# A change to a kernel

A Trainium2 kernel in Tile for eight cores. Each change is traced through the code before it is run; then its result is given, and at the end why.

## The inputs

From the reference program:

~~~python
D_MODEL = 1024
BATCH = 1
SEQ = 1024
DEPTH = 1
ATT_HEADS = 8
ATT_QK_DIM = 64
ATT_V_DIM = 2 * ATT_QK_DIM
ATT_QK_WIDTH = ATT_HEADS * 2 * ATT_QK_DIM
ATT_WIDTH = ATT_HEADS * ATT_V_DIM
Q_BLOCK = 128
REL_BUCKETS = 32
REL_MAX_DIST = 128
SSM_INNER = 2 * D_MODEL
SSM_HEAD_DIM = 64
SSM_HEADS = SSM_INNER // SSM_HEAD_DIM
SSM_GROUPS = 8
SSM_HEADS_PER_GROUP = SSM_HEADS // SSM_GROUPS
SSM_STATE = 128
SSM_CONV = 4
SSM_CHUNK = 256
SSM_CONV_DIM = SSM_INNER + 2 * SSM_GROUPS * SSM_STATE
N_BRANCH = 2
EPS = 1e-6
SPLITS = (ATT_QK_WIDTH, ATT_QK_WIDTH, ATT_WIDTH, ATT_WIDTH,
          SSM_INNER, SSM_CONV_DIM, SSM_HEADS, N_BRANCH * D_MODEL)
D_IN_PROJ = sum(SPLITS)
SPLIT_IDX = [int(v) for v in np.cumsum(SPLITS)[:-1]]
kernel_name = "hybrid_diffattn_mamba2_gated_parallel"
~~~

The reference program's inputs, by name, type and shape, before any split over the cores:

~~~text
x: bfloat16 [1, 1024, 1024]
g_pre: bfloat16 [1, 1024]
w_in: bfloat16 [1, 1024, 12320]
att_lambda_q1: bfloat16 [1, 64]
att_lambda_k1: bfloat16 [1, 64]
att_lambda_q2: bfloat16 [1, 64]
att_lambda_k2: bfloat16 [1, 64]
att_subln_g: bfloat16 [1, 128]
rel_bias: bfloat16 [32, 8]
conv_w: bfloat16 [1, 4, 4096]
conv_b: bfloat16 [1, 4096]
dt_bias: bfloat16 [1, 32]
a_log: bfloat16 [1, 32]
d_skip: bfloat16 [1, 32]
ssm_norm_g: bfloat16 [1, 2048]
w_att_proj: bfloat16 [1, 1024, 1024]
w_ssm_proj: bfloat16 [1, 2048, 1024]
w_out: bfloat16 [1, 1024, 1024]
g_post: bfloat16 [1, 1024]
~~~

## The kernel

This version passes the check below.

~~~python
import math
import ml_dtypes
import numpy as np
import concourse.bass as bass
from concourse import mybir
from concourse.libnrt import PhysicalAddress, logical_to_physical_core_id
from concourse.replica_groups import get_dma_mask_from_physical
BF = mybir.dt.bfloat16
F32 = mybir.dt.float32
AF = mybir.ActivationFunctionType
OP = mybir.AluOpType
AX = mybir.AxisListType
GROUPS = [list(range(8))]
EPS = 1e-6
NEG = -1e30
P = 128
LAMBDA_INIT = 0.8 - 0.6 * math.exp(-0.3 * 0)
OFF_Q, OFF_K, OFF_V, OFF_G = 0, 1024, 2048, 3072
OFF_Z, OFF_XS, OFF_B, OFF_C = 4096, 6144, 8192, 9216
OFF_DT, OFF_M = 10240, 10272
def input_shard_spec():
    return {}
def _bucket(n):
    nf = np.maximum(n, 1).astype(np.float32)
    large = 16 + (np.log(nf / np.float32(16)) / np.float32(math.log(8.0)) * np.float32(16)).astype(np.int32)
    large = np.minimum(large, 31)
    return np.where(n < 16, n, large)
def _constants():
    i = np.arange(P)
    ident = np.eye(P)
    flip = np.eye(P)[::-1]
    cbm = np.where(i[None, :] >= i[:, None], 0.25, 0.0)
    ones = np.ones((P, P))
    packed = np.concatenate([ident, flip, cbm, ones], axis=1)
    tri = np.where(i[None, :] >= i[:, None], 1.0, 0.0)
    packed32 = np.concatenate([tri, np.ones((P, P))], axis=1)
    m = np.arange(384)
    dist = 255 - m
    oh = np.zeros((33, 384))
    ok = dist >= 0
    b = _bucket(np.maximum(dist, 0))
    oh[b[ok], m[ok]] = 1.0
    oh[31, ok] -= 1.0
    oh[32, ~ok] = NEG
    return (
        packed.astype(np.float32).astype(ml_dtypes.bfloat16),
        packed32.astype(np.float32),
        oh.astype(np.float32).astype(ml_dtypes.bfloat16),
    )
def _routes(arm):
    me = arm.logical % 8
    base = arm.logical - me
    res = []
    for r in range(8):
        phys = logical_to_physical_core_id(base + r, arm.node_id_4)
        res.append((PhysicalAddress.from_phys(phys), get_dma_mask_from_physical(int(arm) % 128, phys)))
    return me, res
def _send0(tc, cc, every, mine, sems, entry):
    for arm in tc.SwitchCoreId([mybir.EngineType.Pool], n=128):
        me, routes = _routes(arm)
        if me:
            pa, mask = routes[0]
            cc.remote_dma_fused([bass.RemoteDMATransfer(
                dma_engine_mask=mask,
                src=mine,
                dst=bass.Dst(every[:, me, :], rid=pa.rid, pnc=pa.pnc, write_sem=sems[me - 1].sem),
            )])
        else:
            if entry:
                cc.wait_entry_barrier(synchronizes=entry)
            for r in range(1, 8):
                cc.wait_inc(sems[r - 1], bin(routes[r][1]).count("1"), acquire=[every[:, r, :]])
def kernel(tc, ins, outs):
    nc = tc.nc
    ins = {k: v[:] for k, v in ins.items()}
    pid = nc.partition_id()
    V, S, G, T = nc.vector, nc.scalar, nc.gpsimd, nc.tensor
    cbf_np, cf_np, oh_np = _constants()
    cbf_d = nc.inline_tensor(cbf_np, name="cbf")
    cf_d = nc.inline_tensor(cf_np, name="cf")
    oh_d = nc.inline_tensor(oh_np, name="oh")
    gvec_d = nc.dram_tensor("gvec", [1, 384], BF)
    seen_d = nc.dram_tensor("seen", [1, 64], BF)
    acs_d = nc.dram_tensor("acsrows", [32, P], F32)
    x = ins["x"][0]
    w_in = ins["w_in"][0]
    out = outs[0][0]
    with (
        tc.sbuf_pool(name="cst", bufs=1) as cst,
        tc.sbuf_pool(name="wk", bufs=2) as wk,
        tc.psum_pool(name="ps", bufs=3) as ps,
        tc.psum_pool(name="ps1", bufs=1) as ps1,
        tc.psum_pool(name="ps4", bufs=3) as ps4,
    ):
        def mm(name="mm"):
            return ps.tile([P, 512], F32, name=name, tag="mm")
        def sm(shape, dt=F32, name="sm"):
            return ps1.tile(shape, dt, name=name, tag="sm")
        def tp(shape, dt=BF, name="tp"):
            return ps1.tile(shape, dt, name=name, tag="tp")
        with tc.block(schedule_with_timeline_sim=True):
            order = tc.manual_schedule(engines={mybir.EngineType.SP, mybir.EngineType.Pool})
            order.__enter__()
            SP, POOL = mybir.EngineType.SP, mybir.EngineType.Pool
            wr = w_in.rearrange("(k p) n -> p k n", p=P)
            def wslice(off, width):
                return wr[:, :, off:off + 8 * width][:, :, bass.ds(pid * width, width)]
            def crow(ap, off, width):
                return ap[:, off:off + 8 * width][:, bass.ds(pid * width, width)]
            x_sb = cst.tile([P, 8, 1024], BF, name="x_sb", tag="x16")
            gpr = cst.tile([8, P], BF, name="gpr")
            cbf = cst.tile([P, 512], BF, name="cbf")
            ident, flip = cbf[:, 0:128], cbf[:, 128:256]
            cbmask, ones_bf = cbf[:, 256:384], cbf[:, 384:512]
            cf = cst.tile([P, 256], F32, name="cf")
            tri, ones_f = cf[:, 0:128], cf[:, 128:256]
            w_big = cst.tile([P, 8, 1284], BF, name="w_big", tag="w20")
            w_q, w_k, w_vgd = w_big[:, :, 0:128], w_big[:, :, 128:256], w_big[:, :, 256:516]
            w_xbc, w_z = w_big[:, :, 516:1028], w_big[:, :, 1028:1284]
            rows = cst.tile([32, P], BF, name="rows")
            relc = cst.tile([33, 1], BF, name="relc")
            oh = cst.tile([33, 384], BF, name="oh")
            mhalf = cst.tile([P, 8], F32, name="mhalf")
            qz = cst.tile([P, 2, 1024], BF, name="qz", tag="qz4")
            lamv = cst.tile([P, 4, 64], BF, name="lamv")
            brow = cst.tile([P, 12], BF, name="brow")
            cbrow = cst.tile([P, 512], BF, name="cbrow")
            uT = cst.tile([P, 4, 1027], BF, name="uT", tag="u8")
            gsb = cst.tile([1, 384], BF, name="gsb")
            hank = cst.tile([P, 256], BF, name="hank")
            w_m = [cst.tile([P, 8, 1024], BF, name=f"w_m{j}", tag="x16" if j == 0 else "w_m1") for j in range(2)]
            w_ssm = cst.tile([P, 16, 1024], BF, name="w_ssm")
            x_own = cst.tile([64, 2, 1024], BF, name="x_own")
            xr = x.rearrange("(i p) d -> p i d", p=P)
            cw, cb_in = ins["conv_w"][0], ins["conv_b"]
            wtile = wk.tile([P, P], BF, name="wtile", tag="am")
            V.memset(wtile[:], 1.0)
            V.memset(relc[:], 1.0)
            V.memset(rows[:], 0.0)
            V.memset(qz[64:128, 0, :], 0.0)
            V.memset(qz[0:64, 1, :], 0.0)
            V.memset(cbrow[:], 0.0)
            V.memset(uT[:, :, 0:3], 0.0)
            for j in range(2):
                nc.scalar.dma_start(out=x_sb[:, j, :], in_=xr[:, j, :])
            G.memset(mhalf[:], -0.5)
            nc.gpsimd.dma_start(out=relc[0:32, :], in_=ins["rel_bias"][:, bass.ds(pid, 1)])
            nc.gpsimd.dma_start(out=rows[8:12, :], in_=crow(cw, 2048, 128))
            nc.gpsimd.dma_start(out=rows[12:16, :], in_=crow(cw, 3072, 128))
            for blk in range(2):
                nc.gpsimd.dma_start(out=rows[4 * blk:4 * blk + 4, :], in_=crow(cw, 0, 256)[:, blk * P:(blk + 1) * P])
            for j in range(2, 4):
                nc.sync.dma_start(out=x_sb[:, j, :], in_=xr[:, j, :])
            nc.sync.dma_start(out=ident, in_=cbf_d[:, 0:128])
            nc.sync.dma_start(out=oh[:], in_=oh_d[:])
            nc.sync.dma_start(out=gpr[:], in_=ins["g_pre"].rearrange("a (b c) -> (a b) c", c=P))
            nc.sync.dma_start(out=w_q, in_=wslice(OFF_Q, 128))
            nc.sync.dma_start(out=w_k, in_=wslice(OFF_K, 128))
            bank = ps1.tile([P, 512], F32, name="bank", tag="sm")
            warm = bank[:, 0:128]
            for j in range(52):
                T.matmul(warm, wtile[:], wtile[:], start=j == 0, stop=j == 51)
            gp_ps = tp([P, 8])
            T.transpose(gp_ps[:], gpr[:], ident[0:8, 0:8])
            gpre = cst.tile([P, 8], F32, name="gpre")
            V.tensor_copy(gpre[:], gp_ps[:])
            gps = bank[0:1, 0:384]
            T.matmul(gps, relc[:], oh[:], start=True, stop=True)
            S.copy(gsb[:], gps)
            nc.sync.dma_start(out=gvec_d[:], in_=gsb[:])
            nc.sync.dma_start(out=w_vgd[:, :, 0:128], in_=wslice(OFF_V, 128))
            nc.sync.dma_start(out=w_vgd[:, :, 128:256], in_=wslice(OFF_G, 128))
            nc.sync.dma_start(out=w_vgd[:, :, 256:260], in_=wslice(OFF_DT, 4))
            for j in range(2):
                nc.sync.dma_start(out=x_sb[:, 4 + 2 * j:6 + 2 * j, :], in_=xr[:, 4 + 2 * j:6 + 2 * j, :])
            base = gvec_d[:]
            han_ap = bass.AP(base.tensor, base.offset, [[1, P], [1, 256]])
            nc.sync.dma_start(out=hank[:], in_=han_ap)
            nc.sync.dma_start(out=cbf[:, 128:512], in_=cbf_d[:, 128:512])
            for j, nm in enumerate(("dt_bias", "a_log", "d_skip")):
                nc.sync.dma_start(out=brow[:, 4 * j:4 * j + 4], in_=ins[nm][:, bass.ds(pid * 4, 4)].to_broadcast([P, 4]))
            nc.sync.dma_start(out=w_xbc[:, :, 384:512], in_=wslice(OFF_C, 128))
            nc.sync.dma_start(out=w_xbc[:, :, 256:384], in_=wslice(OFF_B, 128))
            nc.sync.dma_start(out=w_xbc[:, :, 0:256], in_=wslice(OFF_XS, 256))
            nc.sync.dma_start(out=cbrow[0:1, 0:256], in_=crow(cb_in, 0, 256))
            nc.sync.dma_start(out=cbrow[0:1, 256:384], in_=crow(cb_in, 2048, 128))
            nc.sync.dma_start(out=cbrow[0:1, 384:512], in_=crow(cb_in, 3072, 128))
            nc.sync.dma_start(out=cf[:], in_=cf_d[:])
            nc.sync.dma_start(out=w_z, in_=wslice(OFF_Z, 256))
            for g in range(2):
                nc.sync.dma_start(out=x_own[:, g, :], in_=x[512 * g:512 * g + 512, :][bass.ds(pid * 64, 64), :])
            for j in range(2):
                nc.sync.dma_start(out=w_m[j][:], in_=wr[:, :, OFF_M + 1024 * j:OFF_M + 1024 * j + 1024])
            xss = cst.tile([P, 8], F32, name="xss")
            xrs = cst.tile([P, 8], F32, name="xrs")
            hT = cst.tile([P, 8, 1024], BF, name="hT", tag="h16")
            kT = cst.tile([P, 1024], BF, name="kT")
            v_sb = cst.tile([P, 8, P], BF, name="v_sb")
            gs = cst.tile([P, 8, P], BF, name="gs")
            dtr = cst.tile([P, 8, 4], F32, name="dtr")
            def norm_half(h):
                tiles = [ps4.tile([P, 2, 512], BF, name="tx", tag="S") for _ in range(3)] + [ps.tile([P, 2, 512], BF, name="tx", tag="mm")]
                for pair in range(2):
                    i0 = 4 * h + 2 * pair
                    junk = wk.tile([P, 1024], BF, name="junk", tag="p0")
                    S.activation(junk[:], x_sb[:, i0, :], AF.Square, accum_out=xss[:, i0:i0 + 1])
                    junk2 = wk.tile([P, 1024], BF, name="junk2", tag="am")
                    if not h and pair:
                        S.activation(junk2[:], x_sb[:, i0 + 1, :], AF.Square, accum_out=xss[:, i0 + 1:i0 + 2])
                    else:
                        V.tensor_tensor_reduce(junk2[:], x_sb[:, i0 + 1, :], x_sb[:, i0 + 1, :], 1.0, 0.0, OP.mult, OP.add, xss[:, i0 + 1:i0 + 2])
                    V.tensor_scalar(xrs[:, i0:i0 + 2], xss[:, i0:i0 + 2], 1.0 / 1024, EPS, OP.mult, OP.add)
                    G.tensor_tensor(xrs[:, i0:i0 + 2], xrs[:, i0:i0 + 2], mhalf[:, 0:2], OP.pow)
                for pair in range(2):
                    i0 = 4 * h + 2 * pair
                    for i in (i0, i0 + 1):
                        xn = wk.tile([P, 1024], BF, name="xn", tag="aT" if pair else "p1")
                        V.tensor_scalar(xn[:], x_sb[:, i, :], xrs[:, i:i + 1], None, OP.mult)
                        c = (i % 4) * P
                        for k in range(8):
                            T.transpose(tiles[k // 2][:, k % 2, c:c + P], xn[:, k * P:(k + 1) * P], ident)
                for k in range(8):
                    dst = hT[:, k, h * 512:h * 512 + 512]
                    if k % 3 == 1:
                        S.activation(dst, tiles[k // 2][:, k % 2, :], AF.Copy, scale=gpre[:, k:k + 1])
                    else:
                        V.tensor_scalar(dst, tiles[k // 2][:, k % 2, :], gpre[:, k:k + 1], None, OP.mult)
            def qk_half(h):
                sl = slice(h * 512, h * 512 + 512)
                pq = mm()
                for k in range(8):
                    T.matmul(pq[:], w_q[:, k, :], hT[:, k, sl], start=k == 0, stop=k == 7)
                V.tensor_scalar(qz[0:64, 0, sl], pq[0:64, :], 0.125, None, OP.mult)
                S.mul(qz[64:128, 1, sl], pq[64:128, :], 0.125)
                pk = mm()
                for k in range(8):
                    T.matmul(pk[:], w_k[:, k, :], hT[:, k, sl], start=k == 0, stop=k == 7)
                S.copy(kT[:, sl], pk[:])
            def vgd(i):
                pv = mm()
                for k in range(8):
                    T.matmul(pv[:, 0:260], hT[:, k, i * P:(i + 1) * P], w_vgd[:, k, :], start=k == 0, stop=k == 7)
                S.copy(v_sb[:, i, :], pv[:, 0:128])
                th = wk.tile([P, P], BF, name="thg")
                S.activation(th[:], pv[:, 128:256], AF.Tanh, scale=0.5)
                V.scalar_tensor_tensor(gs[:, i, :], th[:], 1.0, pv[:, 128:256], OP.add, OP.mult)
                V.tensor_tensor(dtr[:, i, :], pv[:, 256:260], brow[:, 0:4], OP.add)
            hTo = cst.tile([P, 8, 2, 64], BF, name="hTo")
            sendA = cst.tile([P, 8, 3, 64], BF, name="sendA")
            sendB = cst.tile([P, 8, 3, 64], BF, name="sendB")
            recvA = cst.tile([P, 8, 192], BF, name="recvA")
            recvB = cst.tile([P, 8, 192], BF, name="recvB")
            def attend(i):
                n = (i + 1) * P
                pr = []
                st = wk.tile([P, 16], F32, name="st")
                for c in range(2):
                    pc = wk.tile([P, 1024], BF, name=f"p{c}", tag=f"p{c}")
                    sps = []
                    for a in range(0, n, 512):
                        e = min(n, a + 512)
                        lo = max(a, n - 256)
                        sp = ps4.tile([P, 512], F32, name="sp", tag="S")
                        T.matmul(sp[:, 0:e - a], qz[:, c, i * P:(i + 1) * P], kT[:, a:e], start=True, stop=lo >= e)
                        if lo < e:
                            T.matmul(sp[:, lo - a:e - a], flip, hank[:, 256 - n + lo:256 - n + e], start=False, stop=True)
                        j = 2 * len(sps) + c
                        V.tensor_reduce(st[:, j:j + 1], sp[:, 0:e - a], AX.X, OP.max, negate=True)
                        sps.append((sp, a, e))
                    nm = st[:, c:c + 1]
                    if len(sps) == 2:
                        nm = st[:, 4 + c:5 + c]
                        V.tensor_tensor(nm, st[:, c:c + 1], st[:, 2 + c:3 + c], OP.min)
                    for j, (sp, a, e) in enumerate(sps):
                        q = 6 + 2 * j + c
                        S.activation(pc[:, a:e], sp[:, 0:e - a], AF.Exp, bias=nm, accum_out=st[:, q:q + 1])
                    pr.append(pc)
                s0, s1 = st[:, 6:7], st[:, 7:8]
                if n > 512:
                    V.tensor_tensor(st[:, 10:12], st[:, 6:8], st[:, 8:10], OP.add)
                    s0, s1 = st[:, 10:11], st[:, 11:12]
                V.reciprocal(st[:, 12:13], s1)
                V.scalar_tensor_tensor(st[:, 12:13], st[:, 12:13], s0, nlam, OP.mult, OP.mult)
                am = wk.tile([P, 1024], BF, name="am", tag="am")
                for a in range(0, n, 512):
                    e = min(n, a + 512)
                    V.scalar_tensor_tensor(am[:, a:e], pr[1][:, a:e], st[:, 12:13], pr[0][:, a:e], OP.mult, OP.add)
                apx = tp([P, 8, P])
                aT = wk.tile([P, 8, P], BF, name="aT")
                for kb in range(i + 1):
                    T.transpose(apx[:, kb, :], am[:, kb * P:(kb + 1) * P], ident)
                for a in range(0, i + 1, 4):
                    e = min(i + 1, a + 4)
                    S.copy(aT[:, a:e, :], apx[:, a:e, :])
                po = bank[:, 0:128]
                for kb in range(i + 1):
                    T.matmul(po, aT[:, kb, :], v_sb[:, kb, :], start=kb == 0, stop=kb == i)
                osq = wk.tile([P, P], BF, name="osq")
                S.activation(osq[:], po, AF.Square, scale=P ** -0.5, accum_out=st[:, 13:14])
                V.scalar_tensor_tensor(st[:, 14:15], s0, EPS, s0, OP.mult, OP.mult)
                V.tensor_tensor(st[:, 14:15], st[:, 14:15], st[:, 13:14], OP.add)
                G.tensor_tensor(st[:, 15:16], st[:, 14:15], mhalf[:, 0:1], OP.pow)
                og = wk.tile([P, P], BF, name="og")
                V.scalar_tensor_tensor(og[:], po, st[:, 15:16], gs[:, i, :], OP.mult, OP.mult)
                ot = bank[:, 128:192].bitcast(BF)
                T.transpose(ot, og[:], ident)
                od = (sendB if i // 4 else sendA)[:, 2 * (i % 4):2 * (i % 4) + 2, 0, :]
                V.tensor_scalar(od, ot.rearrange("p (a b) -> p a b", a=2), sg[:], None, OP.mult)
            bc = cst.tile([P, 2, 1024], BF, name="bc")
            BT, CT = bc[:, 0, :], bc[:, 1, :]
            btk = cst.tile([P, 8, P], BF, name="btk")
            def xbc_half(h):
                sl = slice(h * 512, h * 512 + 512)
                for blk in (3, 2, 0, 1):
                    pu = mm()
                    for k in range(8):
                        T.matmul(pu[:], w_xbc[:, k, blk * P:(blk + 1) * P], hT[:, k, sl], start=k == 0, stop=k == 7)
                    S.copy(uT[:, blk, 3 + h * 512:3 + h * 512 + 512], pu[:])
                for blk in (3, 2):
                    pc = mm()
                    for tap in range(4):
                        T.matmul(pc[:], diag[:, 4 * blk + tap, :], uT[:, blk, tap + h * 512:tap + h * 512 + 512], start=tap == 0, stop=False)
                    T.matmul(pc[:].rearrange("p (a b) -> p a b", a=4), cbrow[:, blk * P:(blk + 1) * P], ones_bf.unsqueeze(1).to_broadcast([P, 4, P]), start=False, stop=True)
                    th = wk.tile([P, 512], BF, name="thc")
                    S.activation(th[:], pc[:], AF.Tanh, scale=0.5)
                    V.scalar_tensor_tensor(bc[:, blk - 2, sl], th[:], 1.0, pc[:], OP.add, OP.mult)
                bps2 = tp([P, 4, P])
                for i in range(4):
                    T.transpose(bps2[:, i, :], BT[:, (4 * h + i) * P:(4 * h + i + 1) * P], ident)
                S.copy(btk[:, 4 * h:4 * h + 4, :], bps2[:])
            zs = cst.tile([P, 8, 256], BF, name="zs")
            state = cst.tile([P, 4, 64], F32, name="state")
            def bc64(ap):
                return ap.unsqueeze(2).to_broadcast([P, 4, 64])
            def zproj(i):
                pz = mm()
                for k in range(8):
                    T.matmul(pz[:, 0:256], hT[:, k, i * P:(i + 1) * P], w_z[:, k, :], start=k == 0, stop=k == 7)
                th = wk.tile([P, 256], BF, name="thz")
                S.activation(th[:], pz[:, 0:256], AF.Tanh, scale=0.5)
                V.scalar_tensor_tensor(zs[:, i, :], th[:], 1.0, pz[:, 0:256], OP.add, OP.mult)
            stbs = {}
            xdone = {}
            def rowload(i):
                rowb = rowbs[i] = wk.tile([P, 4, P], F32, name="rowb")
                nc.scalar.dma_start(out=rowb[:].rearrange("p a b -> p (a b)"), in_=acs_d[4 * i:4 * i + 4, :].rearrange("(o a) b -> o (a b)", o=1).to_broadcast([P, 512]))
            def xconv(i):
                px = mm()[:, 0:256]
                T.matmul(px, ones_bf, cbrow[:, 0:256], start=True, stop=False)
                for blk in range(2):
                    for tap in range(4):
                        T.matmul(px[:, blk * P:(blk + 1) * P], uT[:, blk, tap + i * P:tap + i * P + P], diag[:, 4 * blk + tap, :], start=False, stop=blk == 1 and tap == 3)
                th = wk.tile([P, 256], BF, name="thx")
                S.activation(th[:], px, AF.Tanh, scale=0.5)
                xs = wk.tile([P, 4, 64], BF, name="xs")
                V.scalar_tensor_tensor(xs[:].rearrange("p a b -> p (a b)"), th[:], 1.0, px, OP.add, OP.mult)
                XE = wk.tile([P, 4, 64], BF, name="XE")
                G.tensor_tensor(XE[:], xs[:], bc64(xe[:, i, :]), OP.mult)
                X = wk.tile([P, 4, 64], BF, name="X")
                G.tensor_tensor(X[:], xs[:], bc64(xw[:, i, :]), OP.mult)
                xdone[i] = xs, XE, X
            def chunk(i):
                xs, XE, X = xdone.pop(i)
                sb = ps4.tile([P, 512], F32, name="sb", tag="S")
                pcb, pst, off = sb[:, 256:384], sb[:, 0:256], sb[:, 256:512]
                tk = slice(i * P, i * P + P)
                T.matmul(pcb, BT[:, tk], CT[:, tk], start=True, stop=True)
                cbt = wk.tile([P, P], BF, name="cbt")
                V.tensor_tensor(cbt[:], pcb, cbmask, OP.mult)
                rowb = rowbs.pop(i)
                G.tensor_tensor(rowb[:], rowb[:], nacs[:, 4 * i:4 * i + 4].unsqueeze(2).to_broadcast([P, 4, P]), OP.add)
                V.tensor_scalar(rowb[:], rowb[:], 0.0, None, OP.min)
                L = wk.tile([P, 4, P], BF, name="L")
                S.activation(L[:], rowb[:], AF.Exp)
                if i < 6:
                    rowload(i + 2)
                if i > 0:
                    ead = wk.tile([P, 4, P], BF, name="ead")
                    idiag(ead[:], ea[:, i, :])
                    T.matmul(off, CT[:, tk], stbs[i - 1][:].rearrange("p a b -> p (a b)"), start=True, stop=True)
                    co = wk.tile([P, 4, 64], BF, name="co")
                    S.copy(co[:].rearrange("p a b -> p (a b)"), off)
                if i < 7:
                    T.matmul(pst, btk[:, i, :], XE[:].rearrange("p a b -> p (a b)"), start=True, stop=True)
                    stf = state[:].rearrange("p a b -> p (a b)")
                    if i == 0:
                        V.tensor_copy(stf, pst)
                    else:
                        G.tensor_tensor(state[:], state[:], bc64(etot[:, i, :]), OP.mult)
                        V.tensor_tensor(stf, stf, pst, OP.add)
                    stb = stbs[i] = wk.tile([P, 4, 64], BF, name="stb")
                    S.copy(stb[:].rearrange("p a b -> p (a b)"), stf)
                M = wk.tile([P, 4, P], BF, name="M")
                V.tensor_tensor(M[:], L[:], cbt[:].unsqueeze(1).to_broadcast([P, 4, P]), OP.mult)
                py = ps4.tile([P, 512], F32, name="sa", tag="S")[:, 0:256]
                for h in range(4):
                    pyh = py[:, h * 64:h * 64 + 64]
                    T.matmul(pyh, dskd[:, h, :], xs[:, h, :], start=h == 0, stop=False)
                for h in range(4):
                    pyh = py[:, h * 64:h * 64 + 64]
                    T.matmul(pyh, M[:, h, :], X[:, h, :], start=False, stop=i == 0 and h == 3)
                if i > 0:
                    for h in range(4):
                        pyh = py[:, h * 64:h * 64 + 64]
                        T.matmul(pyh, ead[:, h, :], co[:, h, :], start=False, stop=h == 3)
                y2 = wk.tile([P, 256], BF, name="y2")
                V.tensor_tensor(y2[:], py, zs[:, i, :], OP.mult)
                ys = wk.tile([P, 256], BF, name="ys")
                sy = wk.tile([P, 2], F32, name="sy")
                S.activation(ys[:], y2[:], AF.Square, scale=1.0 / 16, accum_out=sy[:, 0:1])
                V.tensor_scalar(sy[:, 0:1], sy[:, 0:1], 4 * EPS, None, OP.add)
                G.tensor_tensor(sy[:, 1:2], sy[:, 0:1], mhalf[:, 0:1], OP.pow)
                yn = wk.tile([P, 256], BF, name="yn")
                V.tensor_scalar(yn[:], y2[:], sy[:, 1:2], None, OP.mult)
                yp = bank[:, 256 + 128 * (i % 2):384 + 128 * (i % 2)].bitcast(BF).rearrange("p (a b) -> p a b", a=2)
                for blk in range(2):
                    T.transpose(yp[:, blk, :], yn[:, blk * P:(blk + 1) * P], ident)
                yd = (sendB if i // 4 else sendA)[:, 2 * (i % 4):2 * (i % 4) + 2, 1:3, :]
                for blk in range(2):
                    S.activation(yd[:, :, blk, :], yp[:, blk, :].rearrange("p (a b) -> p a b", a=2), AF.Copy, scale=prm[:, 16 + blk:17 + blk])
            gate = cst.tile([P, 2, 2, 512], BF, name="gate")
            mf = cst.tile([P, 2, 512], BF, name="mf", tag="u8")
            fin = cst.tile([64, 2, 1024], BF, name="fin", tag="qz4")
            fs = cst.tile([64, 4], F32, name="fs")
            def gates(g, j):
                pg = mm()
                for ct in range(8):
                    for k in range(8):
                        T.matmul(pg[:, ct * 64:ct * 64 + 64], w_m[j][:, k, ct * P:ct * P + P], hTo[:, k, g, :], start=ct == 0 and k == 0, stop=ct == 7 and k == 7)
                S.activation(gate[:, g, j, :], pg[:], AF.Tanh, scale=0.5)
            def big(g):
                return ps4.tile([P, 512], F32, name="tail", tag="S") if g else mm()
            def yatt(g):
                src = recvB if g else recvA
                pa = big(g)
                for ct in range(8):
                    for k in range(8):
                        T.matmul(pa[:, ct * 64:ct * 64 + 64], w_att[:, k, ct * P:ct * P + P], src[:, k, 0:64], start=ct == 0 and k == 0, stop=ct == 7 and k == 7)
                V.scalar_tensor_tensor(mf[:, g, :], gate[:, g, 0, :], 1.0, pa[:], OP.add, OP.mult)
            mixT = cst.tile([P, 2, 8, 64], BF, name="mixT")
            def yssm(g, half):
                src, c0 = recvB if g else recvA, 64
                pb = big(g)
                for ct in range(4):
                    cc = 4 * half + ct
                    for k in range(16):
                        o = c0 + 64 * (k % 2)
                        T.matmul(pb[:, ct * 64:ct * 64 + 64], w_ssm[:, k, cc * P:cc * P + P], src[:, k // 2, o:o + 64], start=ct == 0 and k == 0, stop=ct == 3 and k == 15)
                sl = slice(256 * half, 256 * half + 256)
                mb = wk.tile([P, 256], BF, name="mb", tag="thz")
                V.scalar_tensor_tensor(mb[:], gate[:, g, 1, sl], 1.0, pb[:, 0:256], OP.add, OP.mult)
                V.tensor_tensor(mixT[:, g, 4 * half:4 * half + 4, :].rearrange("p a b -> p (a b)"), mb[:], mf[:, g, sl], OP.add)
            def wout(g):
                uT = wk.tile([P, 8, 64], BF, name="uTo", tag="am")
                sq = wk.tile([P, 8, 64], BF, name="sqo", tag="p0")
                parts = ((0, 4), (4, 6), (6, 8))
                pfs = [big(1) for _ in parts]
                for kh in range(2):
                    for (lo, hi), pf in zip(parts, pfs):
                        for ct in range(lo, hi):
                            for k in range(4 * kh, 4 * kh + 4):
                                o = (ct - lo) * 64
                                T.matmul(pf[:, o:o + 64], w_out[:, k, ct * P:ct * P + P], mixT[:, g, k, :], start=ct == lo and k == 0, stop=ct == hi - 1 and k == 7)
                for (lo, hi), pf in zip(parts, pfs):
                    n = hi - lo
                    pv = pf[:, 0:n * 64].rearrange("p (a b) -> p a b", a=n)
                    S.activation(sq[:, lo:hi, :], pv, AF.Square, scale=1.0 / 32)
                    V.tensor_tensor(uT[:, lo:hi, :], pv, prm[:, 20 + lo:20 + hi].unsqueeze(2).to_broadcast([P, n, 64]), OP.mult)
                up = [tp([P, 8, P]), big(1)[:].bitcast(BF).rearrange("p (a b) -> p a b", b=P)]
                for ct in range(8):
                    T.transpose(up[ct // 4][0:64, ct % 4, :], uT[:, ct, :], ident)
                ss = bank[0:64, 192 + g:193 + g]
                for ct in range(8):
                    T.matmul(ss, sq[:, ct, :], ones_bf[:, 0:1], start=ct == 0, stop=ct == 7)
                V.tensor_scalar(fs[:, 2 * g:2 * g + 1], ss, 4 * EPS, None, OP.add)
                return up
            def finish(g, up):
                rs = fs[:, 2 * g + 1:2 * g + 2]
                G.tensor_tensor(rs, fs[:, 2 * g:2 * g + 1], mhalf[0:64, 0:1], OP.pow)
                V.scalar_tensor_tensor(fin[:, g, 0:512], up[0][0:64, 0:4, :].rearrange("p a b -> p (a b)"), rs, x_own[:, g, 0:512], OP.mult, OP.add)
                sc = wk.tile([64, 512], BF, name="sc", tag="thc")
                S.activation(sc[:], up[1][0:64, 0:4, :].rearrange("p a b -> p (a b)"), AF.Copy, scale=rs)
                V.tensor_tensor(fin[:, g, 512:1024], sc[:], x_own[:, g, 512:1024], OP.add)
            def low(f, *a):
                with tc.high_priority(offset=-300):
                    f(*a)
            norm_half(0)
            nc.gpsimd.dma_start(out=rows[16:18, :], in_=crow(ins["ssm_norm_g"], 0, 256).rearrange("a (b c) -> (a b) c", c=P))
            nc.gpsimd.dma_start(out=rows[18:19, :], in_=ins["att_subln_g"])
            nc.gpsimd.dma_start(out=rows[20:28, :], in_=ins["g_post"].rearrange("a (b c) -> (a b) c", c=P))
            for j, nm in enumerate(("att_lambda_q1", "att_lambda_k1", "att_lambda_q2", "att_lambda_k2")):
                nc.gpsimd.dma_start(out=lamv[:, j, :], in_=ins[nm].to_broadcast([P, 64]))
            lam = cst.tile([P, 4], F32, name="lam")
            lscr = cst.tile([P, 64], F32, name="lscr")
            for j in range(2):
                V.tensor_tensor_reduce(lscr[:], lamv[:, 2 * j, :], lamv[:, 2 * j + 1, :], 1.0, 0.0, OP.mult, OP.add, lam[:, j:j + 1])
            S.activation(lam[:, 0:2], lam[:, 0:2], AF.Exp)
            V.tensor_tensor(lam[:, 2:3], lam[:, 1:2], lam[:, 0:1], OP.subtract)
            V.tensor_scalar(lam[:, 3:4], lam[:, 2:3], LAMBDA_INIT, None, OP.subtract)
            nlam = lam[:, 3:4]
            qk_half(0)
            for i in range(4): vgd(i)
            norm_half(1)
            prow_ps = tp([P, 32])
            T.transpose(prow_ps[:], rows[:], ident[0:32, 0:32])
            prm = cst.tile([P, 32], F32, name="prm")
            V.tensor_copy(prm[:], prow_ps[:])
            sg = cst.tile([P, 1], F32, name="sg")
            V.tensor_scalar(sg[:], prm[:, 18:19], 0.5 * (1.0 - LAMBDA_INIT), None, OP.mult)
            diag = cst.tile([P, 16, P], BF, name="diag")
            for j in (12, 13, 14, 15, 8, 9, 10, 11, 0, 1, 2, 3, 4, 5, 6, 7):
                G.tensor_scalar(diag[:, j, :], ident, prm[:, j:j + 1], None, OP.mult)
            order.__exit__(None, None, None)
            order = tc.manual_schedule(engines={mybir.EngineType.SP})
            order.__enter__()
            attend(0)
            attend(1)
            qk_half(1)
            for i in range(4, 8): vgd(i)
            for g in range(2):
                G.tensor_copy(hTo[:, :, g, :], hT[:, :, 512 * g:512 * g + 512][:, :, bass.ds(pid * 64, 64)])
            dt = cst.tile([P, 8, 4], F32, name="dt")
            S.activation(dt[:], dtr[:], AF.Softplus)
            aneg = cst.tile([P, 4], F32, name="aneg")
            S.activation(aneg[:], brow[:, 4:8], AF.Exp)
            adt = cst.tile([P, 8, 4], F32, name="adt")
            V.scalar_tensor_tensor(adt[:], dt[:], -1.0, aneg[:].unsqueeze(1).to_broadcast([P, 8, 4]), OP.mult, OP.mult)
            adtf = adt[:].rearrange("p a b -> p (a b)")
            acp = bank[:, 192:256]
            T.matmul(bank[:, 192:224], tri, adtf, start=True, stop=True)
            T.matmul(bank[:, 224:256], ones_f, adtf, start=True, stop=True)
            acs = cst.tile([P, 64], F32, name="acs")
            V.tensor_copy(acs[:], acp)
            nacs = cst.tile([P, 32], F32, name="nacs")
            V.tensor_scalar(nacs[:], acs[:, 0:32], -1.0, None, OP.mult)
            eat = cst.tile([P, 64], F32, name="eat")
            S.activation(eat[:], acs[:], AF.Exp)
            ea = eat[:, 0:32].rearrange("p (a b) -> p a b", b=4)
            etot = eat[:, 32:64].rearrange("p (a b) -> p a b", b=4)
            dte = cst.tile([P, 32], F32, name="dte")
            V.tensor_tensor(dte[:], acs[:, 32:64], acs[:, 0:32], OP.subtract)
            S.activation(dte[:], dte[:], AF.Exp)
            xw = cst.tile([P, 8, 4], F32, name="xw")
            V.tensor_scalar(xw[:], dt[:], 0.5, None, OP.mult)
            xe = cst.tile([P, 8, 4], F32, name="xe")
            V.scalar_tensor_tensor(xe[:].rearrange("p a b -> p (a b)"), dte[:], 0.125, dt[:].rearrange("p a b -> p (a b)"), OP.mult, OP.mult)
            dsk = cst.tile([P, 4], F32, name="dsk")
            V.tensor_scalar(dsk[:], brow[:, 8:12], 0.5, None, OP.mult)
            def idiag(out_ap, ap):
                G.tensor_tensor(out_ap, ident.unsqueeze(1).to_broadcast([P, 4, P]), ap.unsqueeze(2).to_broadcast([P, 4, P]), OP.mult)
            dskd = cst.tile([P, 4, P], BF, name="dskd")
            idiag(dskd[:], dsk[:])
            rps = bank[0:32, 256:384]
            T.matmul(rps, adtf, tri, start=True, stop=True)
            rf = cst.tile([32, P], F32, name="rf")
            V.tensor_copy(rf[:], rps)
            nc.sync.dma_start(out=acs_d[:], in_=rf[:])
            rowbs = {}
            for i in range(2): rowload(i)
            for j in range(2):
                nc.sync.dma_start(out=w_ssm[:, 8 * j:8 * j + 8], in_=ins["w_ssm_proj"][0].rearrange("(k p) n -> p k n", p=P)[:, 8 * j:8 * j + 8])
            attend(2)
            attend(3)
            xbc_half(0)
            xconv(0)
            attend(4)
            zproj(0)
            zproj(1)
            xconv(1)
            chunk(0)
            attend(5)
            xconv(2)
            chunk(1)
            xbc_half(1)
            for i in range(2, 5): zproj(i)
            xconv(3)
            chunk(2)
            for i in range(5, 8): zproj(i)
            xconv(4)
            chunk(3)
            w_att = cst.tile([P, 8, 1024], BF, name="w_att", tag="w20")
            nc.sync.dma_start(out=w_att[:], in_=ins["w_att_proj"][0].rearrange("(k p) n -> p k n", p=P))
            with tc.collective(replica_groups=GROUPS, shared_outs=[recvA[:], recvB[:]], sems=2) as cc:
                def exchange(j, dst, src):
                    inc = cc.remote_dma_broadcast_einops(dst, src, remote_sem=cc.sems[j], rearrange="R P S F -> S P R F")
                    cc.wait_inc(cc.sems[j], inc, acquire=[dst])
                exchange(0, recvA[:], sendA[:].rearrange("p a b c -> p a (b c)"))
                nc.sync.dma_start(out=seen_d[:], in_=recvA[0:1, 0, 0:64])
                w_out = cst.tile([P, 8, 1024], BF, name="w_out", tag="h16")
                nc.sync.dma_start(out=w_out[:], in_=ins["w_out"][0].rearrange("(k p) n -> p k n", p=P))
                attend(6)
                xconv(5)
                chunk(4)
                for j in range(2): low(gates, 0, j)
                attend(7)
                xconv(6)
                chunk(5)
                xconv(7)
                low(yatt, 0)
                for half in range(2): low(yssm, 0, half)
                chunk(6)
                chunk(7)
                exchange(1, recvB[:], sendB[:].rearrange("p a b c -> p a (b c)"))
            up = wout(0)
            finish(0, up)
            for j in range(2): gates(1, j)
            yatt(1)
            for half in range(2): yssm(1, half)
            up = wout(1)
            order.__exit__(None, None, None)
        order = tc.manual_schedule(engines={POOL, SP, mybir.EngineType.Activation})
        order.__enter__()
        every = [w_m[g][0:64] for g in range(2)]
        with tc.collective(replica_groups=GROUPS, shared_outs=every, sems=14) as cc:
            _send0(tc, cc, every[0], fin[:, 0, :], cc.sems[0:7], every)
            finish(1, up)
            _send0(tc, cc, every[1], fin[:, 1, :], cc.sems[7:14], None)
        nc.sync.dma_start(out=out[0:64, :], in_=fin[:, 0, :])
        nc.sync.dma_start(out=out[64:512, :].rearrange("(r p) d -> p r d", p=64), in_=every[0][:, 1:8, :])
        nc.sync.dma_start(out=out[512:576, :], in_=fin[:, 1, :])
        for lo, hi, eng in ((1, 3, nc.scalar), (4, 6, nc.sync), (3, 4, nc.scalar), (6, 8, nc.sync)):
            eng.dma_start(out=out[512 + lo * 64:512 + hi * 64, :].rearrange("(r p) d -> p r d", p=64), in_=every[1][:, lo:hi, :])
        order.__exit__(None, None, None)
~~~

## The check

Each version is built for the chip and then run in the instruction-level simulator with its race detector on. The run must end, and the outputs must be finite and agree with the reference within bounds. A version can fail by a data race, a semaphore race, a deadlock, NaN or inf, wrong values, a read of memory that it has not written, or a refusal by the build. The simulator fills memory that was never written with NaN and refuses most reads of bytes that still belong to an earlier tile. Tile gives a tile its slot at its first write; tiles of one tag take their slots in the order in which the code first writes them, while other ready work may be reordered; a deadlock over slots is found when the kernel is built.

## Change 1, to the kernel above

~~~diff
--- before.py
+++ after.py
@@ -342,7 +342,7 @@
             stbs = {}
             xdone = {}
             def rowload(i):
-                rowb = rowbs[i] = wk.tile([P, 4, P], F32, name="rowb")
+                rowb = rowbs[i] = wk.tile([P, 4, P], F32, name="rowb", bufs=3)
                 nc.scalar.dma_start(out=rowb[:].rearrange("p a b -> p (a b)"), in_=acs_d[4 * i:4 * i + 4, :].rearrange("(o a) b -> o (a b)", o=1).to_broadcast([P, 512]))
             def xconv(i):
                 px = mm()[:, 0:256]
@@ -372,8 +372,8 @@
                 V.tensor_scalar(rowb[:], rowb[:], 0.0, None, OP.min)
                 L = wk.tile([P, 4, P], BF, name="L")
                 S.activation(L[:], rowb[:], AF.Exp)
-                if i < 6:
-                    rowload(i + 2)
+                if i < 8 - 3:
+                    rowload(i + 3)
                 if i > 0:
                     ead = wk.tile([P, 4, P], BF, name="ead")
                     idiag(ead[:], ea[:, i, :])
@@ -556,7 +556,7 @@
             V.tensor_copy(rf[:], rps)
             nc.sync.dma_start(out=acs_d[:], in_=rf[:])
             rowbs = {}
-            for i in range(2): rowload(i)
+            for i in range(3): rowload(i)
             for j in range(2):
                 nc.sync.dma_start(out=w_ssm[:, 8 * j:8 * j + 8], in_=ins["w_ssm_proj"][0].rearrange("(k p) n -> p k n", p=P)[:, 8 * j:8 * j + 8])
             attend(2)
~~~

### Trace

1. The diff, in order.
 - Hunk 1: the `rowb` tile `[P, 4, P]` F32 in pool `wk` gets `bufs=3` for its tag, where the pool gives 2.
 - Hunk 2: `chunk(i)` now calls `rowload(i + 3)` under `i < 8 - 3`, where it called `rowload(i + 2)` under `i < 6`.
 - Hunk 3: the preload loop runs for i = 0, 1, 2. No PSUM bank, semaphore or send buffer changes.

2. Do hunks 2 and 3 load every row once, before its `rowbs.pop(i)`? The preload fills keys 0, 1, 2. `chunk(0)` pops 0 and loads 3; `chunk(2)` pops 2 and loads 5; `chunk(4)` pops 4 and loads 7; `chunk(5)` to `chunk(7)` load nothing. Keys 0 to 7 each appear once. The slice `acs_d[4 * i:4 * i + 4, :]` ends at row 32 for i = 7, inside `[32, P]`. Closed by those indices.

3. Could the third slot cause a slot deadlock or stale read? First writes go 0, 1, 2 into three slots, then row 3 takes the slot of row 0. The last reader of row 0 is `S.activation(L[:], rowb[:], AF.Exp)`, which stands just before `rowload(3)` in the same `chunk(0)`. Row 7 likewise follows the activation of row 4. No load waits on a later reader. The tile's release orders the DMA write after that activation.

4. Does the extra preload read `acs_d` before it is written? `nc.sync.dma_start(out=acs_d[:], in_=rf[:])` writes all 32 rows ahead of all three loads in the code, and row 2 reads rows 8 to 11 of the same tensor. The dependency is the one rows 0 and 1 have. The Trainium skill's DMA page says a shared engine or queue does not order two DMAs, so the semaphore wait Tile makes for the tracked dependency is what closes this.

5. Hunk 1 adds 4·128·4 = 2048 bytes per partition. Is there room? The `cst` total is added first, small tiles rounded up to 32 bytes.
 - Weights and shared tags: `x16` 16384, `w20` 20544, `w_m1` 16384, `w_ssm` 32768, `h16` 16384, `u8` 8224, `qz4` 4096: 114784.
 - Constants and early tiles: `gpr` 256, `cbf` 1024, `cf` 1024, `rows` 256, `relc` 32, `oh` 768, `mhalf` 32, `lamv` 512, `brow` 32, `cbrow` 1024, `gsb` 768, `hank` 512, `x_own` 4096, `xss` and `xrs` 64, `gpre` 32: 10432, running 125216.
 - Activations: `kT`, `v_sb`, `gs` 6144, `dtr` 128, `hTo` 2048, four send and receive tiles 12288, `bc` 4096, `btk` 2048, `zs` 4096, `state` 1024, `gate` 4096, `mixT` 2048, `fs` 32: 38048, running 163264.
 - Late tiles: `lam` 32, `lscr` 256, `prm` 128, `sg` 32, `diag` 4096, the ten from `dt` to `dsk` 1344, `dskd` 1024, `rf` 512: 7424, giving 170688.

6. Pool `wk` before the change, two slots per tag: `am`, `p0`, `p1`, `aT` 16384; `thg` 512; `st` 128; `osq` and `og` 1024; `thc` 2048; `thz` 1024; `rowb` 4096; `thx` 1024; `xs`, `XE`, `X` 3072; `cbt` 512; `L`, `ead`, `M` 6144; `co` and `stb` 2048; `y2`, `ys`, `yn` 3072; `sy` 64. Sum 41152.

7. The total before the change is 170688 + 41152 = 211840. The Trainium skill's SBUF page gives 224 KiB active less 16 KiB of DMA-descriptor scratch, about 208 KiB or 212992 bytes. The passing version leaves 1152 bytes. With the third `rowb` slot the total is 213888, which is 896 bytes over.

8. Could rounding hide the overflow? The rounding on `relc`, `brow`, `u8`, `lam`, `fs`, `sg`, `aneg`, `dsk` and `sy` amounts to under 200 bytes, less than 896. Could tags overlap in time to save space? The pools `cst` and `wk` are open together for the whole kernel and each tag holds its own slots, so no printed line lets `rowb` borrow another tag's bytes. The finding stands unless the usable limit is higher than the stated figure.

9. Weighing: the ordering and indices of the deeper prefetch are sound, and no race, stale read or deadlock follows from steps 2 to 4. The single fault is space: 2048 bytes asked where about 1152 remain. Allocation is settled at build time, ahead of any run, so the forecast is that the build refuses the kernel for lack of SBUF space. The remaining doubt is the exact usable limit.

Verdict before the run: the build refuses it (chance of passing: 14 in 100).

### Result

The version was refused by the build.

~~~text
ValueError: Not enough space for pool "wk" with 42.1875 kb per partition, max_allocated=0 in MemoryType.SB. There was 41.15625 kb per partition left
Pool allocated at kernel.py:110
~~~

## Trying a fix

Step 7 found it: `wk` wants 42.1875 kb, which is 43200 bytes, step 6's 41152 plus 2048; 41.15625 kb, 42144 bytes, was left. The repair must free 1056 bytes. Writing `M` over `L` frees 2048 and keeps three `rowb` slots.

~~~diff
--- before.py
+++ after.py
@@ -391,6 +391,5 @@
                     stb = stbs[i] = wk.tile([P, 4, 64], BF, name="stb")
                     S.copy(stb[:].rearrange("p a b -> p (a b)"), stf)
-                M = wk.tile([P, 4, P], BF, name="M")
-                V.tensor_tensor(M[:], L[:], cbt[:].unsqueeze(1).to_broadcast([P, 4, P]), OP.mult)
+                V.tensor_tensor(L[:], L[:], cbt[:].unsqueeze(1).to_broadcast([P, 4, P]), OP.mult)
                 py = ps4.tile([P, 512], F32, name="sa", tag="S")[:, 0:256]
                 for h in range(4):
@@ -399,5 +398,5 @@
                 for h in range(4):
                     pyh = py[:, h * 64:h * 64 + 64]
-                    T.matmul(pyh, M[:, h, :], X[:, h, :], start=False, stop=i == 0 and h == 3)
+                    T.matmul(pyh, L[:, h, :], X[:, h, :], start=False, stop=i == 0 and h == 3)
                 if i > 0:
                     for h in range(4):
~~~

`wk` falls to 41152 bytes, 40.1875 kb, with 992 bytes spare. The product overwrites each `L` element at its own place, in the same dtype, and only the matmuls read it. `L` now holds its slot until those matmuls, as `M` did. That wait points only to earlier code, so a slot cycle is unlikely. A later fault hidden by the refusal is the remaining risk. Chance of passing: 93 in 100.

The patched version passed the check.

The run confirms that 2048 bytes taken from `wk` suffice; it was not run on a chip. The patch cures the fault. It gives up `M`'s own slots: the `Exp` into `L` in `chunk(i + 2)`, the last reader of its `rowb`, now waits for the matmuls of `chunk(i)`. The outputs `ys` and `osq`, never read, could instead share the slots of `thx` and `thg`, which frees 1536 bytes; that version was not run.

## Why change 1 failed

The build refuses the version for space in SBUF. The rule is that the slots of every tag in `cst` and `wk`, both open for the whole kernel, must fit together in the usable bytes of a partition. The usable size comes from the Trainium skill's SBUF page, and the build's message applies the rule to `wk`.

Before the change `rowb` had the pool's two slots, and the pools fitted with 992 bytes to spare.

On a chip. The build refuses this version, so no program exists and nothing reaches a chip.

The trace in hindsight. The forecast was right. Step 5's 2048 bytes for the slot and step 6's sum for `wk` decide it, and the message confirms the pool size exactly.

Step 7 is false in "leaves 1152 bytes" and "896 bytes over": by the message the spare was 992 and the excess is 1056. Step 8 measures the rounding against that same 896; its conclusion stands. Step 9 repeats "about 1152 remain"; the value is 992.

The `cst` sum of 170688 recounts correctly from the printed tiles. Against 212992 the message implies 170848 taken, so 160 bytes are not explained by printed lines. The result closes the doubt left open in steps 8 and 9 about the usable limit: it leaves no more room than they assumed. Steps 2 to 4 hold, and the patched version keeps that order of loads.

To carry over. When a change adds a slot to one tag in a nearly full SBUF, add up every tag of all open pools in bytes and compare with the usable size. An elementwise result of the same shape and dtype may be written over its input when nothing later needs the input's old value, which frees a whole tag if no other tile uses it.
